# Two-layer transformer trunk with latent, sparse and retention attention

A Trainium2 kernel in Tile, and a series of changes to it. Each change is traced through the code, then its result is given.

The kernel runs two layers over 512 tokens: normalisation, three kinds of attention joined in `mix`, an output projection and a squared-ReLU MLP, with channels on the partitions. TensorE multiplies values split into a high and a low part, accumulating in PSUM tags of 3, 3 and 2 slots, while ScalarE and VectorE evacuate and, with GpSimd, split and rotate, and DMAs load weights and move rows. Probabilities and values meet late: `push` keeps up to `LAG` = 4 `pv_step` or `dsa_pv` closures pending, so each product is issued four scores after its own score, or at an earlier `flush`. SBUF tiles share slots by tag (g, x, u, qk, p, v), and tracked dependencies order every read and write. A slot passes to the next tile of its tag once all accesses to the old tile are done.

## The inputs

The reference program's inputs, by name, type and shape:

~~~text
x: float32 [1, 512, 1024]
g_mix: float32 [2, 1024]
w_in: float32 [2, 1024, 2760]
g_q: float32 [2, 768]
w_uq: float32 [2, 768, 768]
g_kv: float32 [2, 256]
w_ukv: float32 [2, 256, 1024]
g_ret: float32 [2, 256]
w_out: float32 [2, 1024, 1024]
g_mlp: float32 [2, 1024]
w_ff1: float32 [2, 1024, 4096]
w_ff2: float32 [2, 4096, 1024]
g_final: float32 [1024]
~~~

## The kernel

This version passes the check below.

~~~python
from collections import deque
import numpy as np
import concourse.bass as bass
import concourse.tile as tile
from concourse import mybir
from concourse._compat import with_exitstack
F32 = mybir.dt.float32
FR = mybir.dt.float32r
BF = mybir.dt.bfloat16
AF = mybir.ActivationFunctionType
ALU = mybir.AluOpType
AX = mybir.AxisListType
P = 128
T = 512
NB = 4
DEPTH = 2
KD = 8
EPS = 1e-6
LAG = 4
TOPN = 6
PEB = 3
GB = 17
PB = 6
HP_W = 100
HP_E = 60
LP_T = 200
FT = 1
WB = 4
TOPK = 128
NEG = -1e30
GONE = -3e38
IDX_SCALE = (8 ** -0.5) * (32 ** -0.5)
A_SCALE = 96 ** -0.5
B_SCALE = 64 ** -0.5
G_MIX, G_MLP, G_Q, G_KV, G_RET, G_LAYER = 0, 8, 16, 22, 24, 26
G_FIN = DEPTH * G_LAYER
T_C64, T_S64, T_C32, T_S32, T_CM, T_SM, T_RQ, T_RK = 0, 1, 2, 3, 4, 5, 6, 10
@with_exitstack
def trunk_kernel(ctx, tc, xT, gains, win, wtk, wuq, wukv, wout, wff1, wff2, tabs, cf, cb, outT):
    nc = tc.nc
    PS = bass.MemoryType.PSUM
    one = ctx.enter_context(tc.tile_pool(name="one", bufs=1))
    sb = ctx.enter_context(tc.tile_pool(name="sb", bufs=1))
    pp = ctx.enter_context(tc.tile_pool(name="pp", bufs=1, space=PS))
    dp = ctx.enter_context(tc.tile_pool(name="dp", bufs=1, space=bass.MemoryType.DRAM))
    xd = [dp.tile([P, T], F32, name=f"xd{k}") for k in range(KD)]
    count = {"n": 0, "w": 0}
    def nm(s):
        count["n"] += 1
        return f"{s}_{count['n']}"
    def S(tag, bufs, shape=None, dt=F32):
        return sb.tile(shape or [P, T], dt, tag=tag, bufs=bufs, name=nm(tag))
    def g_(dt=F32, shape=None):
        return S("g", GB, shape, dt)
    def x_():
        return S("x", 8)
    def u_(dt=FR):
        return S("u", 16, None, dt)
    def qk_():
        return S("qk", 8, [P, 2, T], FR)
    def p_():
        return S("p", PB, [P, 2, T], FR)
    def v_(shape):
        return S("v", 4, shape, FR)
    def tiny(w, tag="tiny", bufs=8, dt=F32):
        return sb.tile([P, w], dt, tag=tag, bufs=bufs, name=nm(tag))
    def mm_ps():
        return pp.tile([P, T], F32, tag="mm", bufs=3, name=nm("mm"))
    def sc_ps():
        return pp.tile([P, T], F32, tag="sc", bufs=3, name=nm("sc"))
    def o_ps():
        return pp.tile([P, T], F32, tag="o", bufs=2, name=nm("o"))
    def R(ap):
        return ap.bitcast(F32)
    def mm(out, lhsT, rhs, start, stop):
        nc.tensor.matmul(out, lhsT, rhs, start=start, stop=stop)
    def mm3(out, ah, al, bh, bl, start, stop):
        mm(out, ah, bh, start, False)
        mm(out, ah, bl, False, False)
        mm(out, al, bh, False, stop)
    nc.scalar.preload_act_table_set("natural_log_exp_and_others")
    gn = one.tile([P, G_FIN + 8], F32, name="gn")
    nc.sync.dma_start(gn, gains)
    x = [x_() for k in range(KD)]
    for k in range(KD):
        nc.sync.dma_start(x[k], xT[k])
    cft = one.tile([P, 640], F32, name="cft")
    nc.sync.dma_start(cft, cf)
    ident, cmq, m01, blk = cft[:, 0:128], cft[:, 128:256], cft[:, 256:512], cft[:, 512:640]
    cbt = one.tile([P, 1024], BF, name="cbt")
    nc.sync.dma_start(cbt, cb)
    id4, cq256, ck256 = cbt[:, 0:512], cbt[:, 512:768], cbt[:, 768:1024]
    idb = cbt[:, 0:128]
    ones = one.tile([P, 1], F32, name="ones")
    nc.gpsimd.memset(ones, 1.0)
    epst = one.tile([P, 1], F32, name="epst")
    nc.gpsimd.memset(epst, EPS)
    def gcol(i):
        return gn[:, i : i + 1]
    mode = {"hi": "a", "lo": "v"}
    def copy_fr(out, src, eng):
        if eng == "a":
            nc.scalar.activation(out, src, AF.Copy)
        elif eng == "p":
            nc.gpsimd.tensor_scalar(out, src, 1.0, 1.0, op0=ALU.mult, op1=ALU.mult)
        else:
            nc.vector.tensor_copy(out, src)
    def wchunk(src, width, parts=2):
        with tc.high_priority(HP_W):
            return wchunk_(src, width, parts)
    def wchunk_(src, width, parts):
        raw = S("wr", 2, [P, 1024])[:, :width]
        nc.sync.dma_start(raw, src)
        res = []
        w = width // parts
        for c in range(parts):
            hi, lo = S("wh", WB, None, FR)[:, :w], S("wl", WB, None, FR)[:, :w]
            rc = raw[:, c * w : (c + 1) * w]
            n = count["w"]
            count["w"] += 1
            copy_fr(hi, rc, mode["hi"][n % len(mode["hi"])])
            if mode["lo"][n % len(mode["lo"])] == "v":
                nc.vector.tensor_sub(lo, rc, R(hi))
            else:
                nc.gpsimd.tensor_sub(lo, rc, R(hi))
            res.append((hi, lo))
        return res
    def gemm(wsrc, kk, acts):
        kk = list(kk)
        parts = 2 if len(kk) > 2 else 1
        ch = wchunk(wsrc, len(kk) * P, parts)
        out = mm_ps()
        per = len(kk) // parts
        for j, k in enumerate(kk):
            ah, al = acts[k]
            h, l = ch[j // per]
            js = slice(j % per * P, j % per * P + P)
            mm3(out, h[:, js], l[:, js], ah, al, j == 0, j == len(kk) - 1)
        return out
    def split(src, hi, lo, eng="a"):
        copy_fr(hi, src, eng)
        nc.vector.tensor_sub(lo, src, R(hi))
    def rsqrt4(v, w):
        l = tiny(w)
        nc.scalar.activation(l, v, AF.Ln)
        y = tiny(w)
        nc.scalar.activation(y, l, AF.Exp, scale=-0.5)
        a = tiny(w)
        nc.vector.tensor_mul(a, y, y)
        nc.vector.tensor_mul(a, a, v)
        nc.vector.tensor_scalar(a, a, -0.5, 1.5, op0=ALU.mult, op1=ALU.add)
        nc.vector.tensor_mul(y, y, a)
        return y
    def stats(ss, dim, r2=None):
        ps = sc_ps()
        for b in range(NB):
            mm(ps[:, b : b + 1], ss[:, b * P : (b + 1) * P], ones, True, True)
        v = tiny(4)
        if r2 is None:
            nc.vector.tensor_scalar(v, ps[:, :4], 1.0 / dim, EPS, op0=ALU.mult, op1=ALU.add)
        else:
            nc.vector.scalar_tensor_tensor(v, ps[:, :4], 1.0 / dim, r2, op0=ALU.mult, op1=ALU.mult)
            nc.vector.tensor_scalar(v, v, EPS, None, op0=ALU.add)
        return rsqrt4(v, 4)
    def bcast(y, out):
        ps = sc_ps()
        for b in range(NB):
            nc.tensor.transpose(ps[:, b * P : (b + 1) * P], y[:, b : b + 1].to_broadcast([P, P]), ident)
        nc.scalar.activation(out, ps, AF.Copy)
    def sumsq_add(ss, src, first):
        if first:
            nc.scalar.activation(ss, src, AF.Square)
        else:
            s = g_()
            nc.scalar.activation(s, src, AF.Square)
            nc.gpsimd.tensor_add(ss, ss, s)
    def make_u(xk, gc):
        uh, ul = u_(), u_()
        nc.scalar.activation(uh, xk, AF.Copy, scale=gc)
        nc.vector.scalar_tensor_tensor(ul, xk, gc, R(uh), op0=ALU.mult, op1=ALU.subtract)
        return uh, ul
    def table(i):
        t = g_()
        nc.sync.dma_start(t, tabs[i])
        return t
    def rope(z, ct, st, swaps):
        zs = g_()
        for dst, src in swaps:
            nc.sync.dma_start(zs[dst], z[src])
        nc.gpsimd.tensor_mul(z, z, ct)
        nc.gpsimd.tensor_mul(zs, zs, st)
        nc.vector.tensor_add(z, z, zs)
        return z
    half = [(slice(0, 64), slice(64, 128)), (slice(64, 128), slice(0, 64))]
    odd = [(slice(0, P, 2), slice(1, P, 2)), (slice(1, P, 2), slice(0, P, 2))]
    mixed = []
    for r0, w in ((0, 32), (64, 16), (96, 16)):
        mixed.append((slice(r0, r0 + w), slice(r0 + w, r0 + 2 * w)))
        mixed.append((slice(r0 + w, r0 + 2 * w), slice(r0, r0 + w)))
    k8 = list(range(8))
    ss = S("ss", 1)
    for k in range(KD):
        if k == 0:
            nc.scalar.activation(ss, x[0], AF.Square)
        else:
            s = g_()
            nc.scalar.activation(s, x[k], AF.Square)
            nc.vector.tensor_add(ss, ss, s)
    pend = deque()
    pvs = {}
    def push(f):
        pend.append(f)
        while len(pend) > LAG:
            pend.popleft()()
    def flush():
        while pend:
            pend.popleft()()
    def pv_step(i, ph, pl, vh, vl, done):
        q0 = P * min(i, 2)
        if i == 0:
            pvs["o"], pvs["l"], pvs["h"] = o_ps(), vl, ph
        o = pvs["o"]
        mm(o[:, q0:], vh, ph, i == 0, False)
        mm(o[:, q0:], vh, pl, False, False)
        if i > 0:
            mm(o[:, q0:], vl, ph, False, False)
        if i == NB - 1:
            mm(o, pvs["l"], pvs["h"], False, True)
            done(o)
    def recip(y, s):
        nc.scalar.activation(y, s, AF.Ln)
        nc.scalar.activation(y, y, AF.Exp, scale=-1.0)
        nc.gpsimd.tensor_mul(s, s, y)
    xsrc = xT
    for l in range(DEPTH):
        G0 = l * G_LAYER
        mode.update(hi="a", lo="vvp")
        u = [make_u(x[k], gcol(G0 + G_MIX + k)) for k in range(KD)]
        rtok = tiny(4, "rtok", 2)
        y = stats(ss, 1024)
        nc.vector.tensor_copy(rtok, y)
        rb = g_()
        bcast(rtok, rb)
        def win_tile(n):
            return gemm(win[l, n], k8, u)
        def scaled(ps):
            z = g_()
            with tc.high_priority(HP_E):
                nc.vector.tensor_mul(z, ps, rb)
            return z
        z = scaled(win_tile(0))
        z = rope(z, table(T_CM), table(T_SM), mixed)
        kmh, kml = S("km", 2, None, FR), S("km", 2, None, FR)
        split(z, kmh, kml)
        kst = g_(FR, [96, T])
        nc.sync.dma_start(R(kst[0:32]), R(kmh[96:128]))
        nc.sync.dma_start(R(kst[32:64]), R(kmh[96:128]))
        nc.sync.dma_start(R(kst[64:96]), R(kml[96:128]))
        nc.gpsimd.memset(R(kmh[96:97]), -1.0)
        ct, st = table(T_C32), table(T_S32)
        qst = []
        for t in range(2):
            z = rope(scaled(win_tile(1 + t)), ct, st, half)
            qh, ql = g_(FR), g_(FR)
            split(z, qh, ql)
            s = v_([96, 4, 384])
            nc.sync.dma_start(R(s[0:32]), R(qh[:, P:]))
            nc.sync.dma_start(R(s[32:64]), R(ql[:, P:]))
            nc.sync.dma_start(R(s[64:96]), R(qh[:, P:]))
            qst.append(s)
        vth, vtl = v_([P, NB, 384]), v_([P, NB, 384])
        nc.gpsimd.memset(R(vth[:, :, 0:64]), 1.0)
        nc.gpsimd.memset(R(vtl[:, :, 0:64]), 0.0)
        wtok = tiny(32, "wtok", 1)
        tps = [mm_ps(), mm_ps(), o_ps(), o_ps()]
        for c in range(3):
            nk = min(3, KD - 3 * c)
            for j, (h_, l_) in enumerate(wchunk(wtk[l, c][:, : nk * 328], nk * 328, nk)):
                k = 3 * c + j
                ah, al = u[k]
                for b in range(NB):
                    bs = slice(b * P, (b + 1) * P)
                    mm3(tps[b][:, :328], ah[:, bs], al[:, bs], h_, l_, k == 0, k == KD - 1)
        for b in range(NB):
            o = tps[b]
            z = g_()
            with tc.high_priority(HP_E):
                nc.scalar.activation(z[:, :328], o[:, :328], AF.Copy, scale=rtok[:, b : b + 1])
            nc.vector.tensor_scalar(wtok[:, b * 8 : b * 8 + 8], z[:, 320:328], IDX_SCALE, None, op0=ALU.mult)
            mu = tiny(4)
            zv = z[:, 64:320].rearrange("p (h d) -> p h d", h=4)
            nc.vector.tensor_reduce(mu, zv, axis=AX.X, op=ALU.add)
            nc.vector.tensor_scalar(mu, mu, 1.0 / 64, None, op0=ALU.mult)
            nc.vector.tensor_sub(zv, zv, mu.rearrange("p (h o) -> p h o", o=1).to_broadcast([P, 4, 64]))
            split(z[:, :320], vth[:, b, 64:384], vtl[:, b, 64:384])
        mix = [(None, None)] * 8
        fill_top, fill_ret = deque(), deque()
        maskadd = [cq256, None, None, None]
        accs = [None]
        for j in range(1, NB):
            n = P * (j + 1)
            acc = g_()[:, :n]
            for h in range(8):
                ps = sc_ps()[:, :n]
                mm(ps, qst[h // 4][:, h % 4, (j - 1) * P : j * P], kst[:, :n], True, True)
                r = g_()[:, :n]
                nc.scalar.activation(r, ps, AF.Relu)
                wcol = wtok[:, j * 8 + h : j * 8 + h + 1]
                if h == 0:
                    nc.vector.tensor_scalar(acc, r, wcol, None, op0=ALU.mult)
                else:
                    nc.vector.scalar_tensor_tensor(acc, r, wcol, acc, op0=ALU.mult, op1=ALU.add)
            nc.vector.tensor_add(acc[:, j * P :], acc[:, j * P :], cmq)
            accs.append(acc)
        def top_round(j):
            with tc.high_priority(-LP_T):
                m8 = tiny(8, "m8", 6)
                nc.vector.max(m8, accs[j])
                nc.vector.match_replace(out=accs[j], in_to_replace=m8, in_values=accs[j], imm_value=GONE)
        def top_mask(j):
            ma = S(f"ma{j}", 1, [P, P * (j + 1)], BF)
            nc.vector.tensor_scalar(ma, accs[j], -2e38, NEG, op0=ALU.is_gt, op1=ALU.mult)
            maskadd[j] = ma
        for _ in range(TOPK // 8):
            for j in range(1, NB):
                fill_top.append((top_round, j))
        for j in range(1, NB):
            fill_top.append((top_mask, j))
        def filler(n_top, n_ret):
            for q, n in ((fill_top, n_top), (fill_ret, n_ret)):
                for _ in range(n):
                    if q:
                        f, *a = q.popleft()
                        f(*a)
        rqk = []
        sgs = [None, None]
        rts = [None, None]
        def rq_tile(pr, base, tb):
            z = rope(scaled(win_tile(base + pr)), table(tb + 2 * pr), table(tb + 2 * pr + 1), odd)
            a = qk_()
            split(z, a[:, 0], a[:, 1])
            rqk.append(a)
        def ret_score(pr, e, i):
            rq, rk = rqk[2 * pr], rqk[2 * pr + 1]
            rows = slice(64 * e, 64 * e + 64)
            q0 = P * min(i, 2)
            n = T - q0
            ps = sc_ps()[:, :n]
            ks = slice(i * P, (i + 1) * P)
            mm3(ps, rk[rows, 0, ks], rk[rows, 1, ks], rq[rows, 0, q0:], rq[rows, 1, q0:], True, True)
            pt = p_()[:, :, :n]
            ph, pl = pt[:, 0], pt[:, 1]
            split(ps, ph, pl)
            w = P if i < 3 else 2 * P
            mb = m01[:, 2 * P - w :].rearrange("p (o n) -> p o n", o=1).to_broadcast([P, 2, w])
            nc.gpsimd.tensor_mul(pt[:, :, :w], R(pt[:, :, :w]), mb)
            cs = slice(128 + P * pr, 256 + P * pr)
            push(lambda: pv_step(i, ph, pl, vth[:, i, cs], vtl[:, i, cs], lambda o: ret_done(pr, e, o)))
        def ret_done(pr, e, o):
            rows = slice(64 * e, 64 * e + 64)
            if e == 0:
                rts[pr] = g_()
            rt = rts[pr]
            nc.scalar.activation(rt[rows], o[rows], AF.Copy)
            if e == 0:
                return
            sg = sgs[pr]
            sq = g_()
            nc.scalar.activation(sq, rt, AF.Square)
            ps = sc_ps()
            mm(ps, blk, sq, True, True)
            yv = g_()
            nc.scalar.activation(yv, ps, AF.Ln, bias=epst)
            nc.scalar.activation(yv, yv, AF.Exp, scale=-0.5)
            nc.gpsimd.tensor_mul(sq, yv, yv)
            nc.vector.scalar_tensor_tensor(sq, ps, EPS, sq, op0=ALU.add, op1=ALU.mult)
            nc.gpsimd.tensor_scalar(sq, sq, -0.5, 1.5, op0=ALU.mult, op1=ALU.add)
            nc.gpsimd.tensor_mul(yv, yv, sq)
            nc.vector.scalar_tensor_tensor(rt, rt, gcol(G0 + G_RET + pr), yv, op0=ALU.mult, op1=ALU.mult)
            nc.gpsimd.tensor_mul(rt, rt, sg)
            mh, ml = g_(FR), g_(FR)
            split(rt, mh, ml)
            mix[6 + pr] = (mh, ml)
        dq = []
        def aq_tile(t):
            a = (qk_(), qk_())
            dq.append(a)
            nc.gpsimd.memset(R(a[0][64:96]), 0.0)
            z = rope(scaled(win_tile(9 + t)), table(T_C64), table(T_S64), half)
            qh, ql = g_(FR), g_(FR)
            split(z, qh, ql)
            nc.sync.dma_start(R(a[0][0:64]), R(qh))
            nc.sync.dma_start(R(a[1][0:64]), R(ql))
        def rg_tile(pr):
            sg = scaled(win_tile(7 + pr))
            e = g_()
            nc.vector.tensor_scalar(e, sg, -80.0, -1.0, op0=ALU.max, op1=ALU.mult)
            nc.scalar.activation(e, e, AF.Exp)
            nc.gpsimd.tensor_scalar(e, e, 1.0, 1.0, op0=ALU.mult, op1=ALU.add)
            nc.vector.reciprocal(e, e)
            nc.gpsimd.tensor_mul(sg, sg, e)
            sgs[pr] = sg
        class LowRank:
            def __init__(self, n0, cnt, gc, dim):
                self.n0, self.cnt, self.gc, self.dim = n0, cnt, gc, dim
                self.raws = []
                self.s2 = None
            def tile(self, t):
                if t == 0:
                    self.s2 = S("ss", 1)
                ps = win_tile(self.n0 + t)
                z = x_()
                nc.scalar.activation(z, ps, AF.Copy)
                sumsq_add(self.s2, z, t == 0)
                self.raws.append(z)
            def factor(self):
                r2 = tiny(4)
                nc.vector.tensor_mul(r2, rtok, rtok)
                y = stats(self.s2, self.dim, r2)
                f = tiny(4)
                nc.vector.tensor_mul(f, y, rtok)
                self.fb = g_()
                bcast(f, self.fb)
            def convert(self):
                res = []
                for t in range(self.cnt):
                    z = self.raws[t]
                    nc.vector.scalar_tensor_tensor(z, z, gcol(self.gc + t), self.fb, op0=ALU.mult, op1=ALU.mult)
                    h_, l_ = u_(), u_()
                    split(z, h_, l_, "a")
                    res.append((h_, l_))
                return res
        rq_tile(0, 3, T_RQ)
        filler(FT, 0)
        rq_tile(0, 5, T_RK)
        filler(FT, 0)
        for e in range(2):
            for i in range(NB):
                fill_ret.append((ret_score, 0, e, i))
        rq_tile(1, 3, T_RQ)
        filler(FT, 1)
        rq_tile(1, 5, T_RK)
        filler(FT, 1)
        for e in range(2):
            for i in range(NB):
                fill_ret.append((ret_score, 1, e, i))
        for t in range(2):
            rg_tile(t)
            filler(FT, 1)
        for t in range(2):
            aq_tile(t)
            filler(FT, 1)
        kv = LowRank(11, 2, G0 + G_KV, 256)
        for t in range(2):
            kv.tile(t)
            filler(FT, 1)
        kv.factor()
        cq = LowRank(13, 6, G0 + G_Q, 768)
        for t in range(6):
            cq.tile(t)
            filler(FT, 1)
        filler(0, 16)
        flush()
        cq.factor()
        kvn = kv.convert()
        uq = cq.convert()
        aug = [96, 32]
        rrow = [slice(64, 96), slice(0, 32)]
        krows = [slice(0, 97), slice(0, 128)]
        prow = [slice(0, 96), slice(0, 128)]
        mk = [(qk_(), qk_()) for _ in range(2)]
        mq = {}
        for e in range(2):
            if e:
                nc.gpsimd.memset(R(mk[e][0][32:64]), 0.0)
                nc.gpsimd.memset(R(mk[e][1][32:64]), 0.0)
            nc.gpsimd.memset(R(mk[e][0][aug[e] : aug[e] + 1]), -1.0)
            for i, km in enumerate((kmh, kml)):
                for pr in range(2):
                    nc.sync.dma_start(R(mk[e][i][rrow[e], pr]), R(km[64:96]))
        vv = []
        wk = []
        def round_head(rd):
            vh, vl = v_([P, NB, 2, 192]), v_([P, NB, 2, 192])
            for pr in range(2):
                nc.gpsimd.memset(R(vh[:, :, pr, 64:128]), 1.0)
                nc.gpsimd.memset(R(vl[:, :, pr, 64:128]), 0.0)
            vv.append((vh, vl))
            z = g_()
            ps = gemm(wuq[l, 4 + rd], range(6), uq)
            nc.scalar.activation(z, ps, AF.Copy)
            z = rope(z, table(T_C32), table(T_S32), half)
            rh, rl = g_(FR), g_(FR)
            split(z, rh, rl)
            wk.append((rh, rl))
            ((wkh, wkl),) = wchunk(wukv[l, rd][:, 512:], 512, 1)
            for b in range(NB):
                ps = mm_ps()[:, :256]
                for k in range(2):
                    ah, al = kvn[k]
                    vs = slice(k * 256, 256 + k * 256)
                    mm3(ps, ah[:, b * P : (b + 1) * P], al[:, b * P : (b + 1) * P], wkh[:, vs], wkl[:, vs],
                        k == 0, k == 1)
                dsth = vh[:, b].rearrange("p r (e d) -> p r e d", e=3)[:, :, 0:3:2]
                dstl = vl[:, b].rearrange("p r (e d) -> p r e d", e=3)[:, :, 0:3:2]
                src = ps.rearrange("p (r e d) -> p r e d", r=2, e=2)
                nc.scalar.activation(dsth, src, AF.Copy)
                nc.vector.tensor_sub(dstl, src, R(dsth))
        def pair_q(gp):
            rd, pr = divmod(gp, 2)
            psq = gemm(wuq[l, gp], range(6), uq)
            psk = gemm(wukv[l, rd][:, pr * 256 : pr * 256 + 256], range(2), kvn)
            for e in range(2):
                mq[gp, e] = q = (S("x", 8, None, FR), S("x", 8, None, FR))
                for i in range(2):
                    if e:
                        nc.gpsimd.memset(R(q[i][32:64]), 0.0)
                    nc.sync.dma_start(R(q[i][rrow[e]]), R(wk[rd][i][2 * pr + e : 128 : 4]))
            mtp = tiny(8)
            for e in range(2):
                rows = slice(64 * e, 64 * e + 64)
                q = mq[gp, e]
                split(psq[rows], q[0][rows], q[1][rows])
                split(psk[rows], mk[e][0][rows, pr], mk[e][1][rows, pr])
                kr = prow[e]
                ps = sc_ps()
                for j in range(2):
                    o = ps[:, 256 * j : 256 * j + 256]
                    mm(o, q[0][kr, j * P : (j + 1) * P], mk[e][0][kr, pr, :256], True, False)
                    if j == 0:
                        mm(o, idb, cq256, False, True)
                    else:
                        mm(o[:, P:], idb, cq256[:, :P], False, True)
                nc.vector.tensor_reduce(mtp[:, 4 * e : 4 * e + 2],
                                        ps.rearrange("p (j k) -> p j k", j=2), axis=AX.X, op=ALU.max)
                for j in (2, 3):
                    n = P * (j + 1)
                    ps = sc_ps()[:, :n]
                    mm(ps, q[0][kr, j * P : (j + 1) * P], mk[e][0][kr, pr, :n], True, False)
                    mm(ps[:, j * P :], idb, cq256[:, :P], False, True)
                    nc.vector.tensor_reduce(mtp[:, 4 * e + j : 4 * e + j + 1], ps, axis=AX.X, op=ALU.max)
            ps = sc_ps()
            nc.tensor.transpose(ps[0:8, 0:P], mtp, ident)
            mr = sb.tile([16, P], FR, tag="mr", bufs=2, name=nm("mr"))
            nc.scalar.activation(mr[0:8], ps[0:8, 0:P], AF.Copy)
            for e in range(2):
                nc.sync.dma_start(R(mq[gp, e][0][aug[e] : aug[e] + 1]), R(mr[4 * e : 4 * e + 4]))
        oss = {}
        def pair_done(gp, e, o):
            s = oss[gp] if e else g_()
            oss[gp] = s
            nc.scalar.activation(s[64 * e : 64 * e + 64], o[64 - 64 * e : 128 - 64 * e], AF.Copy)
            oss[gp, e] = o
            if e == 0:
                return
            y = g_()
            recip(y, s)
            for e in range(2):
                rows = slice(64 * e, 64 * e + 64)
                nc.vector.tensor_mul(y[rows], oss[gp, e][rows], y[rows])
            nc.vector.scalar_tensor_tensor(s, s, 2.0, y, op0=ALU.subtract, op1=ALU.mult)
            mt_ = qk_()
            mh, ml = mt_[:, 0], mt_[:, 1]
            nc.scalar.activation(mh, s, AF.Copy, scale=-1.0)
            nc.vector.scalar_tensor_tensor(ml, s, -1.0, R(mh), op0=ALU.mult, op1=ALU.subtract)
            mix[gp] = (mh, ml)
        def pair_attn(gp):
            rd, pr = divmod(gp, 2)
            vh, vl = vv[rd]
            for e in range(2):
                qh, ql = mq[gp, e]
                kh, kl = mk[e][0][:, pr], mk[e][1][:, pr]
                kr, k1 = krows[e], prow[e]
                cs = slice(64 * e, 64 * e + 128)
                for i in range(NB):
                    q0 = P * min(i, 2)
                    n = T - q0
                    ks = slice(i * P, (i + 1) * P)
                    ps = sc_ps()[:, :n]
                    mm(ps, kh[kr, ks], qh[kr, q0:], True, False)
                    mm(ps, kh[k1, ks], ql[k1, q0:], False, False)
                    if i < 3:
                        mm(ps[:, :P], idb, ck256[:, P:], False, False)
                    else:
                        mm(ps, idb, ck256, False, False)
                    mm(ps, kl[k1, ks], qh[k1, q0:], False, True)
                    pe = S("pe", PEB)[:, :n]
                    nc.scalar.activation(pe, ps, AF.Exp, scale=A_SCALE)
                    pt = p_()[:, :, :n]
                    ph, pl = pt[:, 0], pt[:, 1]
                    split(pe, ph, pl, "p")
                    push(lambda i=i, ph=ph, pl=pl, e=e, cs=cs: pv_step(
                        i, ph, pl, vh[:, i, pr, cs], vl[:, i, pr, cs], lambda o: pair_done(gp, e, o)))
        def dsa_max():
            mt = tiny(16, "mt", 2)
            mtv = mt.rearrange("p (h j) -> p j h", j=NB)
            for j in range(NB):
                n = max(2, j + 1) * P
                per = T // n
                for h0 in range(0, 4, per):
                    ps = sc_ps()
                    for h in range(h0, h0 + per):
                        o = ps[:, (h - h0) * n : (h - h0 + 1) * n]
                        mm(o, dq[h // 2][0][0:64, h % 2, j * P : (j + 1) * P], kmh[0:64, :n], True, False)
                        mm(o, idb, maskadd[j][:, :n], False, True)
                    nc.vector.tensor_reduce(mtv[:, j, h0 : h0 + per],
                                            ps[:, : per * n].rearrange("p (h k) -> p h k", h=per),
                                            axis=AX.X, op=ALU.max)
            ps = sc_ps()
            nc.tensor.transpose(ps[0:16, 0:P], mt, ident)
            mr = sb.tile([16, P], FR, tag="mr", bufs=2, name=nm("mr"))
            nc.scalar.activation(mr, ps[0:16, 0:P], AF.Copy)
            for t in range(2):
                nc.sync.dma_start(R(dq[t][0][96:97]), R(mr[8 * t : 8 * t + 8]))
        def dsa_all():
            for t in (4, 5):
                mix[t] = (g_(FR), g_(FR))
            dsa_o = [None]
            def dsa_pv(j, i, ph, pl):
                if i == 0:
                    dsa_o[0] = o_ps()
                o = dsa_o[0]
                mm3(o, vth[:, i, 0:128], vtl[:, i, 0:128], ph, pl, i == 0, i == j)
                if i < j:
                    return
                js = slice(j * P, (j + 1) * P)
                hs = slice(64, 128)
                s, y, oh = g_(), g_(), g_()
                nc.scalar.activation(s[hs], o[0:64], AF.Copy)
                recip(y[hs], s[hs])
                nc.vector.tensor_mul(y[hs], o[hs], y[hs])
                nc.vector.scalar_tensor_tensor(s[hs], s[hs], 2.0, y[hs], op0=ALU.subtract, op1=ALU.mult)
                oh = oh.bitcast(FR)
                nc.scalar.activation(oh[hs], s[hs], AF.Copy, scale=-1.0)
                s4 = s[hs].rearrange("p (t e n) -> p t e n", t=2, e=2)
                h4 = oh[hs].rearrange("p (t e n) -> p t e n", t=2, e=2)
                for h in range(4):
                    rows = slice(64 * (h % 2), 64 * (h % 2) + 64)
                    nc.scalar.activation(mix[4 + h // 2][0][rows, js], s4[:, h // 2, h % 2], AF.Copy, scale=-1.0)
                    nc.vector.scalar_tensor_tensor(mix[4 + h // 2][1][rows, js], s4[:, h // 2, h % 2], -1.0,
                                                   R(h4[:, h // 2, h % 2]), op0=ALU.mult, op1=ALU.subtract)
            def dsa_score(j, i):
                js = slice(j * P, (j + 1) * P)
                ps = sc_ps()
                ks = slice(i * P, (i + 1) * P)
                for t in range(2):
                    pt = ps[:, t * 256 : t * 256 + 256]
                    mm(pt, kmh[0:97, ks], dq[t][0][0:97, :, js], True, False)
                    mm(pt, kmh[0:64, ks], dq[t][1][0:64, :, js], False, False)
                    mm(pt, maskadd[j][:, ks], id4[:, :256], False, False)
                    mm(pt, kml[0:64, ks], dq[t][0][0:64, :, js], False, True)
                pe = S("pe", PEB)
                nc.scalar.activation(pe, ps, AF.Exp, scale=B_SCALE)
                pp_ = p_()
                ph, pl = pp_[:, 0], pp_[:, 1]
                split(pe, ph, pl, "p")
                push(lambda: dsa_pv(j, i, ph, pl))
            for j in range(NB):
                for i in range(j + 1):
                    dsa_score(j, i)
        round_head(0)
        pair_q(0)
        pair_q(1)
        filler(TOPN, 0)
        pair_attn(0)
        filler(60, 0)
        dsa_max()
        pair_attn(1)
        dsa_all()
        round_head(1)
        pair_q(2)
        pair_q(3)
        pair_attn(2)
        pair_attn(3)
        flush()
        ss = S("ss", 1)
        x = [x_() for _ in range(KD)]
        for n in range(KD):
            nc.sync.dma_start(x[n], xsrc[n])
        for n in range(KD):
            ps = gemm(wout[l, n], (6, 7, 4, 5, 0, 1, 2, 3), mix)
            nc.vector.tensor_add(x[n], x[n], ps)
            sumsq_add(ss, x[n], n == 0)
        mode.update(hi="ap", lo="v")
        u = [make_u(x[k], gcol(G0 + G_MLP + k)) for k in range(KD)]
        y = stats(ss, 1024)
        y2 = tiny(4)
        nc.vector.tensor_mul(y2, y, y)
        r2b = g_()
        bcast(y2, r2b)
        ss = S("ss", 1)
        for c in range(4):
            act = []
            for f in range(8):
                ps = gemm(wff1[l, c * 8 + f], k8, u)
                r = g_()
                nc.scalar.activation(r, ps, AF.Relu)
                a = qk_()
                nc.scalar.activation(a[:, 0], r, AF.Square)
                nc.gpsimd.tensor_mul(r, r, r)
                nc.vector.tensor_sub(a[:, 1], r, R(a[:, 0]))
                act.append((a[:, 0], a[:, 1]))
            for n in range(KD):
                ps = gemm(wff2[l, c, n], k8, act)
                t = g_()
                nc.vector.tensor_mul(t, ps, r2b)
                if c < 3:
                    nc.gpsimd.tensor_add(x[n], x[n], t)
                else:
                    nc.vector.tensor_add(x[n], x[n], t)
                    if l + 1 < DEPTH:
                        nc.sync.dma_start(xd[n], x[n])
                    sumsq_add(ss, x[n], n == 0)
        xsrc = xd
    y = stats(ss, 1024)
    rbf = g_()
    bcast(y, rbf)
    for k in range(KD):
        t = g_()
        nc.vector.scalar_tensor_tensor(t, x[k], gcol(G_FIN + k), rbf, op0=ALU.mult, op1=ALU.mult)
        nc.sync.dma_start(outT[k], t)
def _constants():
    import ml_dtypes
    def cs(d):
        inv = (10000.0 ** (-np.arange(0, d, 2) / d)).astype(np.float32)
        ang = (np.arange(T, dtype=np.float32)[:, None] * inv[None, :]).astype(np.float64)
        return np.cos(ang).T, np.sin(ang).T
    def block(d, h):
        c, s = (np.repeat(t, h, 0) for t in cs(d))
        return np.concatenate([c, c]), np.concatenate([-s, s])
    def pairs(d):
        c, s = (np.repeat(t, 2, 0) for t in cs(d))
        s = s.copy()
        s[0::2] *= -1
        return c, s
    lg = np.log1p(-np.exp2(-5.0 - np.arange(4, dtype=np.float32)), dtype=np.float32).astype(np.float64)
    pos = np.arange(T, dtype=np.float64)
    tabs = [*block(64, 2), *block(32, 4)]
    for one, two in zip(block(64, 1), block(32, 1)):
        tabs.append(np.concatenate([one, two, two]))
    c64, s64 = pairs(64)
    for sign, scale in ((1.0, 1.0), (-1.0, 64.0 ** -0.5)):
        for pr in range(2):
            dec = [np.exp(sign * pos * lg[2 * pr + e]) * scale for e in range(2)]
            tabs.append(np.concatenate([c64 * dec[0], c64 * dec[1]]))
            tabs.append(np.concatenate([s64 * dec[0], s64 * dec[1]]))
    tabs = np.stack(tabs).astype(np.float32)
    i = np.arange(P)
    ident = np.eye(P)
    cmq = np.where(i[None, :] <= i[:, None], 0.0, NEG)
    c01 = (i[:, None] <= i[None, :]).astype(np.float64)
    m01 = np.concatenate([np.zeros((P, P)), c01], 1)
    blk = np.kron(np.eye(2), np.full((64, 64), 1.0 / 64))
    cf = np.concatenate([ident, cmq, m01, blk], 1).astype(np.float32)
    ckk = np.where(i[:, None] <= i[None, :], 0.0, NEG)
    full = np.full((P, P), NEG)
    cb = np.concatenate([np.tile(ident, (1, 4)), cmq, full, full, ckk], 1).astype(ml_dtypes.bfloat16)
    return tabs, cf, cb
def _pack(w):
    K, N = w.shape
    return w.reshape(K // P, P, N // P, P).transpose(2, 1, 0, 3).reshape(N // P, P, K)
def _heads(cols, d, h):
    return cols.reshape(-1, h, 2, d // 2).transpose(0, 2, 3, 1).reshape(-1)
def _interleave(cols, d):
    return cols.reshape(-1, 2, d // 2).transpose(0, 2, 1).reshape(-1)
def _layout(inputs):
    f = {k: np.ascontiguousarray(np.asarray(v)) for k, v in inputs.items()}
    o = np.cumsum([0, 768, 256, 32, 256, 64, 64, 256, 32, 8, 256, 256, 256, 256])
    cq, ckv, kr, aq, ak, av, qi, ki, wi, rq, rk, rv, rg = [np.arange(o[i], o[i + 1]) for i in range(13)]
    perm = np.concatenate([ak, kr, ki, _heads(qi, 32, 4), _interleave(rq, 64), _interleave(rk, 64), rg,
                           _heads(aq, 64, 2), ckv, cq])
    tperm = np.concatenate([av, rv, wi])
    uqc = np.arange(768).reshape(8, 96)
    uqperm = np.concatenate([uqc[:, :64].reshape(-1), _heads(uqc[:, 64:].reshape(-1), 32, 4)])
    ukc = np.arange(1024).reshape(8, 128)
    kcols, vcols = ukc[:, :64].reshape(-1), ukc[:, 64:].reshape(-1)
    d = {}
    d["xT"] = np.ascontiguousarray(f["x"][0].T).reshape(KD, P, T)
    gs = []
    for l in range(DEPTH):
        for n in ("g_mix", "g_mlp", "g_q", "g_kv", "g_ret"):
            gs.append(f[n][l].reshape(-1, P).T)
    gs.append(f["g_final"].reshape(-1, P).T)
    d["gains"] = np.concatenate(gs, 1)
    L = range(DEPTH)
    d["win"] = np.stack([_pack(f["w_in"][l][:, perm]) for l in L])
    wtk = np.zeros((DEPTH, 9, P, 328), np.float32)
    for l in L:
        wtk[l, :8] = f["w_in"][l][:, tperm].reshape(KD, P, 328)
    d["wtk"] = wtk.reshape(DEPTH, 3, 3, P, 328).transpose(0, 1, 3, 2, 4).reshape(DEPTH, 3, P, 984)
    d["wuq"] = np.stack([_pack(f["w_uq"][l][:, uqperm]) for l in L])
    wk = np.stack([_pack(f["w_ukv"][l][:, kcols]) for l in L]).reshape(DEPTH, 2, 2, P, 256)
    wk = wk.transpose(0, 1, 3, 2, 4).reshape(DEPTH, 2, P, 512)
    wv = np.stack([f["w_ukv"][l][:, vcols].reshape(2, P, 2, 256).transpose(2, 1, 0, 3).reshape(2, P, 512)
                   for l in L])
    d["wukv"] = np.concatenate([wk, wv], 3)
    mo = np.concatenate([np.arange(t * P, (t + 1) * P) for t in (6, 7, 4, 5, 0, 1, 2, 3)])
    d["wout"] = np.stack([_pack(f["w_out"][l][mo]) for l in L])
    d["wff1"] = np.stack([_pack(f["w_ff1"][l]) for l in L])
    d["wff2"] = np.stack([np.stack([_pack(f["w_ff2"][l][c * 1024 : (c + 1) * 1024]) for c in range(4)])
                          for l in L])
    d["tabs"], d["cf"], d["cb"] = _constants()
    return {k: np.ascontiguousarray(v) for k, v in d.items()}
def kernel(**inputs):
    import concourse.bacc as _bacc
    from concourse.bass_utils import run_bass_kernel_spmd as _run
    d = _layout(inputs)
    nc = _bacc.Bacc("TRN2", target_bir_lowering=False, num_devices=1)
    args = {k: nc.dram_tensor("in_" + k, v.shape, mybir.dt.from_np(v.dtype), kind="ExternalInput").ap()
            for k, v in d.items()}
    args["outT"] = nc.dram_tensor("out_t", (KD, P, T), F32, kind="ExternalOutput").ap()
    with tile.TileContext(nc) as tc:
        trunk_kernel(tc, **args)
    r = _run(nc, [{"in_" + k: v for k, v in d.items()}], core_ids=[0])
    return np.ascontiguousarray(r.results[0]["out_t"].reshape(KD * P, T).T).reshape(1, T, KD * P)
~~~

## The check

Each version is built for the chip and then run in the instruction-level simulator with its race detector on. The run must end, and the outputs must be finite and agree with the reference within bounds. A version can fail by a data race (a PSUM bank conflict among them), a semaphore race, a deadlock, NaN or inf, wrong values, a read of memory that it has not written, or a refusal by the build. The simulator fills memory that was never written with NaN and refuses most reads of bytes that still belong to an earlier tile. Tile gives a tile its slot at its first write; tiles of one tag take their slots in the order in which the code first writes them, while other ready work may be reordered; a deadlock over slots is found when the kernel is built.

## Change 1, to the kernel above

~~~diff
--- before.py
+++ after.py
@@ -421,12 +421,12 @@
                 nc.vector.tensor_mul(f, y, rtok)
                 self.fb = g_()
                 bcast(f, self.fb)
-            def convert(self):
+            def convert(self, alloc):
                 res = []
                 for t in range(self.cnt):
                     z = self.raws[t]
                     nc.vector.scalar_tensor_tensor(z, z, gcol(self.gc + t), self.fb, op0=ALU.mult, op1=ALU.mult)
-                    h_, l_ = u_(), u_()
+                    h_, l_ = alloc(FR), alloc(FR)
                     split(z, h_, l_, "a")
                     res.append((h_, l_))
                 return res
@@ -459,11 +459,10 @@
         for t in range(6):
             cq.tile(t)
             filler(FT, 1)
-        filler(0, 16)
-        flush()
+            if t == 0:
+                kvn = kv.convert(g_)
         cq.factor()
-        kvn = kv.convert()
-        uq = cq.convert()
+        uq = cq.convert(u_)
         aug = [96, 32]
         rrow = [slice(64, 96), slice(0, 32)]
         krows = [slice(0, 97), slice(0, 128)]
@@ -480,19 +479,12 @@
                     nc.sync.dma_start(R(mk[e][i][rrow[e], pr]), R(km[64:96]))
         vv = []
         wk = []
-        def round_head(rd):
+        def round_v(rd):
             vh, vl = v_([P, NB, 2, 192]), v_([P, NB, 2, 192])
             for pr in range(2):
                 nc.gpsimd.memset(R(vh[:, :, pr, 64:128]), 1.0)
                 nc.gpsimd.memset(R(vl[:, :, pr, 64:128]), 0.0)
             vv.append((vh, vl))
-            z = g_()
-            ps = gemm(wuq[l, 4 + rd], range(6), uq)
-            nc.scalar.activation(z, ps, AF.Copy)
-            z = rope(z, table(T_C32), table(T_S32), half)
-            rh, rl = g_(FR), g_(FR)
-            split(z, rh, rl)
-            wk.append((rh, rl))
             ((wkh, wkl),) = wchunk(wukv[l, rd][:, 512:], 512, 1)
             for b in range(NB):
                 ps = mm_ps()[:, :256]
@@ -506,10 +498,23 @@
                 src = ps.rearrange("p (r e d) -> p r e d", r=2, e=2)
                 nc.scalar.activation(dsth, src, AF.Copy)
                 nc.vector.tensor_sub(dstl, src, R(dsth))
+        def round_rope(rd):
+            z = g_()
+            ps = gemm(wuq[l, 4 + rd], range(6), uq)
+            nc.scalar.activation(z, ps, AF.Copy)
+            z = rope(z, table(T_C32), table(T_S32), half)
+            rh, rl = g_(FR), g_(FR)
+            split(z, rh, rl)
+            wk.append((rh, rl))
+        def pair_k(gp):
+            rd, pr = divmod(gp, 2)
+            psk = gemm(wukv[l, rd][:, pr * 256 : pr * 256 + 256], range(2), kvn)
+            for e in range(2):
+                rows = slice(64 * e, 64 * e + 64)
+                split(psk[rows], mk[e][0][rows, pr], mk[e][1][rows, pr])
         def pair_q(gp):
             rd, pr = divmod(gp, 2)
             psq = gemm(wuq[l, gp], range(6), uq)
-            psk = gemm(wukv[l, rd][:, pr * 256 : pr * 256 + 256], range(2), kvn)
             for e in range(2):
                 mq[gp, e] = q = (S("x", 8, None, FR), S("x", 8, None, FR))
                 for i in range(2):
@@ -521,7 +526,6 @@
                 rows = slice(64 * e, 64 * e + 64)
                 q = mq[gp, e]
                 split(psq[rows], q[0][rows], q[1][rows])
-                split(psk[rows], mk[e][0][rows, pr], mk[e][1][rows, pr])
                 kr = prow[e]
                 ps = sc_ps()
                 for j in range(2):
@@ -658,17 +662,25 @@
             for j in range(NB):
                 for i in range(j + 1):
                     dsa_score(j, i)
-        round_head(0)
+        round_v(0)
+        pair_k(0)
+        filler(0, 16)
+        flush()
+        round_rope(0)
         pair_q(0)
+        pair_k(1)
         pair_q(1)
         filler(TOPN, 0)
         pair_attn(0)
         filler(60, 0)
         dsa_max()
+        pair_k(2)
+        round_rope(1)
+        pair_q(2)
         pair_attn(1)
         dsa_all()
-        round_head(1)
-        pair_q(2)
+        round_v(1)
+        pair_k(3)
         pair_q(3)
         pair_attn(2)
         pair_attn(3)
@@ -809,7 +821,7 @@
     args = {k: nc.dram_tensor("in_" + k, v.shape, mybir.dt.from_np(v.dtype), kind="ExternalInput").ap()
             for k, v in d.items()}
     args["outT"] = nc.dram_tensor("out_t", (KD, P, T), F32, kind="ExternalOutput").ap()
-    with tile.TileContext(nc) as tc:
+    with tile.TileContext(nc, schedule_with_timeline_sim=True) as tc:
         trunk_kernel(tc, **args)
     r = _run(nc, [{"in_" + k: v for k, v in d.items()}], core_ids=[0])
     return np.ascontiguousarray(r.results[0]["out_t"].reshape(KD * P, T).T).reshape(1, T, KD * P)
~~~

The change moves the kvn tiles to the g tag, splits round_head and pair_q into round_v, round_rope and pair_k, reorders the calls, and schedules with the timeline simulator. Two things are to be checked: whether the g tag's seventeen slots can serve every first write in order while kvn stays live, and whether each pair_k call writes its mk slice between the old pair's last read and the new pair's first.

`kvn = kv.convert(g_)` writes four g tiles, last read by `round_v(1)` and `pair_k(3)`. `round_rope(0)` meets them beside `accs` 3, `mix[6]` and `mix[7]` 4, and its own `z`, two tables and `zs` 4, which is 15. In `dsa_all` g also holds `mix[6]` and `mix[7]` (4), `rh` and `rl` of `round_rope(1)` (2), and `s` of pairs 0 and 1 (2), because `mt_ = qk_()` waits while `mk` and `dq` hold all eight qk slots. That is 12. With both `y` tiles it is 14, so pair 1's steps finish and free the v slots of `vv[0]`.

`dsa_pv` then wants `s, y, oh` and four tiles for `mix[4]` and `mix[5]`, 19 in all. But `round_v(1)`, `pair_k(3)` and the `wk[rd]` DMAs of `pair_q(3)` first-write no g tile, so they run and free six. The remaining demand is 13 of 17.

`pair_k` writes slice `pr`, which is `gp` modulo 2. Slice 0 is rewritten by `pair_k(2)` after `pair_attn(0)` and before `pair_q(2)`; slice 1 by `pair_k(3)` after `pair_attn(1)` and before `pair_q(3)`. The tracked reads hold each write back, so every reader sees its own pair.

Verdict: it passes the check.

Result: the version passed the check.

## Change 2, on top of change 1

~~~diff
--- before.py
+++ after.py
@@ -378,7 +378,7 @@
             nc.gpsimd.tensor_mul(yv, yv, sq)
             nc.vector.scalar_tensor_tensor(rt, rt, gcol(G0 + G_RET + pr), yv, op0=ALU.mult, op1=ALU.mult)
             nc.gpsimd.tensor_mul(rt, rt, sg)
-            mh, ml = g_(FR), g_(FR)
+            mh, ml = u_(), u_()
             split(rt, mh, ml)
             mix[6 + pr] = (mh, ml)
         dq = []
@@ -674,12 +674,12 @@
         pair_attn(0)
         filler(60, 0)
         dsa_max()
+        round_v(1)
         pair_k(2)
         round_rope(1)
+        pair_attn(1)
         pair_q(2)
-        pair_attn(1)
         dsa_all()
-        round_v(1)
         pair_k(3)
         pair_q(3)
         pair_attn(2)
~~~

The change puts the retention outputs mh and ml in the u tag, and issues round_v(1) before pair_attn(1) and pair_q(2) after it. Two things are to be checked: whether mh and ml can obtain u slots beside the u and uq tiles, and whether vh and vl of round_v(1) can obtain v slots at that point in the order of first writes.

`make_u` fills the sixteen u slots, and every `win_tile` up to `cq.tile(5)` reads them. The first `mh, ml` are written when the twelfth push pops the eighth step, after `cq.tile(3)`, so they wait for that last `win_tile`, which needs nothing from them. Then 2 + 12 (`uq`) + 2 make 16, and u holds.

Of the four v slots `vv[0]` has two and `vth`, `vtl` two, all read after `round_v(1)`. Its first memset waits. Its first three `ps` fill the mm slots, since `nc.scalar.activation(dsth, src, AF.Copy)` needs `vh`. The fourth `ps` waits, and behind it the gemm of `round_rope(1)`, so its `z` is never written.

In g order `y` of `pair_done(0, 1)` comes after that `z`. Without `y`, `nc.vector.tensor_mul(y[rows], oss[gp, e][rows], y[rows])` cannot read pair 0's two o tiles, which fill the o tag. Pair 1's `o_ps()` waits, so its steps never read `vv[0]`; `dsa_pv` queues behind the same tag, so `vth` and `vtl` stay. No v slot is ever freed, and the circle is closed.

Verdict: it deadlocks.

Result: the version deadlocked.

~~~text
DeadlockException: Deadlock detected!
Tile v_560_2291 (needed by I-2293, InstMemset from kernel.py::485) is waiting for a slot of tag 'v' of pool 'sb' (bufs=4); all of that tag's slots are held by v_406_1692, v_407_1693, v_78_347, v_79_348.
Tile wr_686_2858 (needed by I-2859, InstDMACopy from kernel.py::113) is waiting for a slot of tag 'wr' of pool 'sb' (bufs=2); all of that tag's slots are held by wr_614_2520, wr_682_2841.
Tile wh_615_2522 (needed by I-2524, InstActivation from kernel.py::103) is waiting for a slot of tag 'wh' of pool 'sb' (bufs=4); all of that tag's slots are held by wh_563_2299, wh_570_2341, wh_575_2359, wh_577_2363.
Tile mm_568_2330 (needed by I-2331, InstMatmult from kernel.py::76) is waiting for a slot of tag 'mm' of pool 'pp' (bufs=3); all of that tag's slots are held by mm_565_2303, mm_566_2312, mm_567_2321.
[cut]
~~~

## Change 3, on top of change 1

~~~diff
--- before.py
+++ after.py
@@ -19,12 +19,13 @@
 LAG = 4
 TOPN = 6
 PEB = 3
-GB = 17
+GB = 13
+TABB = 2
 PB = 6
 HP_W = 100
 HP_E = 60
 LP_T = 200
-FT = 1
+FT = 2
 WB = 4
 TOPK = 128
 NEG = -1e30
@@ -34,7 +35,7 @@
 B_SCALE = 64 ** -0.5
 G_MIX, G_MLP, G_Q, G_KV, G_RET, G_LAYER = 0, 8, 16, 22, 24, 26
 G_FIN = DEPTH * G_LAYER
-T_C64, T_S64, T_C32, T_S32, T_CM, T_SM, T_RQ, T_RK = 0, 1, 2, 3, 4, 5, 6, 10
+T_64, T_32, T_M, T_RQ, T_RK = 0, 1, 2, 3, 5
 @with_exitstack
 def trunk_kernel(ctx, tc, xT, gains, win, wtk, wuq, wukv, wout, wff1, wff2, tabs, cf, cb, outT):
     nc = tc.nc
@@ -180,11 +181,14 @@
         nc.vector.scalar_tensor_tensor(ul, xk, gc, R(uh), op0=ALU.mult, op1=ALU.subtract)
         return uh, ul
     def table(i):
-        t = g_()
+        t = S("tab", TABB, [P, 2, T])
         nc.sync.dma_start(t, tabs[i])
-        return t
-    def rope(z, ct, st, swaps):
-        zs = g_()
+        return t[:, 0], t[:, 1]
+    def zz_():
+        return S("p", PB, [P, 2, T], F32)
+    def rope(zz, tab, swaps):
+        z, zs = zz[:, 0], zz[:, 1]
+        ct, st = tab
         for dst, src in swaps:
             nc.sync.dma_start(zs[dst], z[src])
         nc.gpsimd.tensor_mul(z, z, ct)
@@ -243,13 +247,11 @@
         bcast(rtok, rb)
         def win_tile(n):
             return gemm(win[l, n], k8, u)
-        def scaled(ps):
-            z = g_()
+        def scaled(ps, z):
             with tc.high_priority(HP_E):
-                nc.vector.tensor_mul(z, ps, rb)
+                nc.vector.tensor_mul(z[:, 0] if len(z.shape) == 3 else z, ps, rb)
             return z
-        z = scaled(win_tile(0))
-        z = rope(z, table(T_CM), table(T_SM), mixed)
+        z = rope(scaled(win_tile(0), zz_()), table(T_M), mixed)
         kmh, kml = S("km", 2, None, FR), S("km", 2, None, FR)
         split(z, kmh, kml)
         kst = g_(FR, [96, T])
@@ -257,10 +259,10 @@
         nc.sync.dma_start(R(kst[32:64]), R(kmh[96:128]))
         nc.sync.dma_start(R(kst[64:96]), R(kml[96:128]))
         nc.gpsimd.memset(R(kmh[96:97]), -1.0)
-        ct, st = table(T_C32), table(T_S32)
+        tab = table(T_32)
         qst = []
         for t in range(2):
-            z = rope(scaled(win_tile(1 + t)), ct, st, half)
+            z = rope(scaled(win_tile(1 + t), zz_()), tab, half)
             qh, ql = g_(FR), g_(FR)
             split(z, qh, ql)
             s = v_([96, 4, 384])
@@ -336,7 +338,7 @@
         sgs = [None, None]
         rts = [None, None]
         def rq_tile(pr, base, tb):
-            z = rope(scaled(win_tile(base + pr)), table(tb + 2 * pr), table(tb + 2 * pr + 1), odd)
+            z = rope(scaled(win_tile(base + pr), zz_()), table(tb + pr), odd)
             a = qk_()
             split(z, a[:, 0], a[:, 1])
             rqk.append(a)
@@ -378,7 +380,7 @@
             nc.gpsimd.tensor_mul(yv, yv, sq)
             nc.vector.scalar_tensor_tensor(rt, rt, gcol(G0 + G_RET + pr), yv, op0=ALU.mult, op1=ALU.mult)
             nc.gpsimd.tensor_mul(rt, rt, sg)
-            mh, ml = g_(FR), g_(FR)
+            mh, ml = u_(), u_()
             split(rt, mh, ml)
             mix[6 + pr] = (mh, ml)
         dq = []
@@ -386,13 +388,13 @@
             a = (qk_(), qk_())
             dq.append(a)
             nc.gpsimd.memset(R(a[0][64:96]), 0.0)
-            z = rope(scaled(win_tile(9 + t)), table(T_C64), table(T_S64), half)
+            z = rope(scaled(win_tile(9 + t), zz_()), table(T_64), half)
             qh, ql = g_(FR), g_(FR)
             split(z, qh, ql)
             nc.sync.dma_start(R(a[0][0:64]), R(qh))
             nc.sync.dma_start(R(a[1][0:64]), R(ql))
         def rg_tile(pr):
-            sg = scaled(win_tile(7 + pr))
+            sg = scaled(win_tile(7 + pr), g_())
             e = g_()
             nc.vector.tensor_scalar(e, sg, -80.0, -1.0, op0=ALU.max, op1=ALU.mult)
             nc.scalar.activation(e, e, AF.Exp)
@@ -499,10 +501,10 @@
                 nc.scalar.activation(dsth, src, AF.Copy)
                 nc.vector.tensor_sub(dstl, src, R(dsth))
         def round_rope(rd):
-            z = g_()
+            zz = zz_()
             ps = gemm(wuq[l, 4 + rd], range(6), uq)
-            nc.scalar.activation(z, ps, AF.Copy)
-            z = rope(z, table(T_C32), table(T_S32), half)
+            nc.scalar.activation(zz[:, 0], ps, AF.Copy)
+            z = rope(zz, table(T_32), half)
             rh, rl = g_(FR), g_(FR)
             split(z, rh, rl)
             wk.append((rh, rl))
@@ -515,6 +517,7 @@
         def pair_q(gp):
             rd, pr = divmod(gp, 2)
             psq = gemm(wuq[l, gp], range(6), uq)
+            psk = gemm(wukv[l, rd][:, pr * 256 : pr * 256 + 256], range(2), kvn)
             for e in range(2):
                 mq[gp, e] = q = (S("x", 8, None, FR), S("x", 8, None, FR))
                 for i in range(2):
@@ -526,6 +529,7 @@
                 rows = slice(64 * e, 64 * e + 64)
                 q = mq[gp, e]
                 split(psq[rows], q[0][rows], q[1][rows])
+                split(psk[rows], mk[e][0][rows, pr], mk[e][1][rows, pr])
                 kr = prow[e]
                 ps = sc_ps()
                 for j in range(2):
@@ -756,7 +760,7 @@
             dec = [np.exp(sign * pos * lg[2 * pr + e]) * scale for e in range(2)]
             tabs.append(np.concatenate([c64 * dec[0], c64 * dec[1]]))
             tabs.append(np.concatenate([s64 * dec[0], s64 * dec[1]]))
-    tabs = np.stack(tabs).astype(np.float32)
+    tabs = np.stack(tabs).astype(np.float32).reshape(-1, 2, P, T).transpose(0, 2, 1, 3)
     i = np.arange(P)
     ident = np.eye(P)
     cmq = np.where(i[None, :] <= i[:, None], 0.0, NEG)
@@ -821,7 +825,7 @@
     args = {k: nc.dram_tensor("in_" + k, v.shape, mybir.dt.from_np(v.dtype), kind="ExternalInput").ap()
             for k, v in d.items()}
     args["outT"] = nc.dram_tensor("out_t", (KD, P, T), F32, kind="ExternalOutput").ap()
-    with tile.TileContext(nc, schedule_with_timeline_sim=True) as tc:
+    with tile.TileContext(nc) as tc:
         trunk_kernel(tc, **args)
     r = _run(nc, [{"in_" + k: v for k, v in d.items()}], core_ids=[0])
     return np.ascontiguousarray(r.results[0]["out_t"].reshape(KD * P, T).T).reshape(1, T, KD * P)
~~~

The change loads rope tables in pairs under a tab tag, places rope operands in p and retention outputs in u, cuts g to thirteen slots, raises FT, recomputes psk in pair_q, and drops the timeline-simulator flag. Two things are to be checked: whether thirteen g slots serve all first writes in order, and whether six p slots hold the zz tiles beside the pending pt tiles.

`mh, ml = u_(), u_()`, the tab tag and `zz_()` take the retention outputs and rope operands out of g. The peak before attention is in `ret_done(0, 1)`: `accs` 3, `kvn` 4, `sgs` 2, `rt`, `sq`, `yv`, which is 12. In `dsa_all` g holds `kvn` 4, `rh` and `rl` 2, and `s` of pairs 0 and 1, kept while `mt_` waits for `dq`'s qk slots: 8, or 10 with both `y`. So pair 1's steps finish and free `vv[0]`.

`dsa_pv` wants 7 more, 15 against 13. `round_v(1)`, `pair_k(3)` and `pair_q(3)` read `kvn` and `wk` without first-writing a g tile, so they run and free 6. The demand becomes 9, and g holds.

`push` leaves at most four steps pending, each with one `pt`, and `pvs["h"]` keeps the `pt` of step 0 until step 3: five. The next `pt` makes six, and its push pops a step. A `zz` can take the sixth slot instead, as in `aq_tile(1)`, and the next `pt` then waits until it is emptied; `round_rope(1)` finds pair 0's last four steps pending. A `zz` is emptied by `split` into km, qk or g tiles, which wait on no later p tile, so six slots suffice.

Verdict: it passes the check.

Result: the version passed the check.

## Change 4, on top of change 3

~~~diff
--- before.py
+++ after.py
@@ -517,7 +517,6 @@
         def pair_q(gp):
             rd, pr = divmod(gp, 2)
             psq = gemm(wuq[l, gp], range(6), uq)
-            psk = gemm(wukv[l, rd][:, pr * 256 : pr * 256 + 256], range(2), kvn)
             for e in range(2):
                 mq[gp, e] = q = (S("x", 8, None, FR), S("x", 8, None, FR))
                 for i in range(2):
@@ -529,7 +528,6 @@
                 rows = slice(64 * e, 64 * e + 64)
                 q = mq[gp, e]
                 split(psq[rows], q[0][rows], q[1][rows])
-                split(psk[rows], mk[e][0][rows, pr], mk[e][1][rows, pr])
                 kr = prow[e]
                 ps = sc_ps()
                 for j in range(2):
~~~

The change removes from pair_q the psk gemm and its split into mk, leaving pair_k as the writer of those rows. Two things are to be checked: whether pair_k for each pair is issued before the pair_q and pair_attn that read its mk slice, and whether that slice still holds that pair's keys at every such read.

`pair_k(gp)` multiplies `wukv[l, rd][:, pr * 256 : pr * 256 + 256]` by `kvn` and splits both 64-row halves into `mk[e][0][rows, pr]` and `mk[e][1][rows, pr]`, the product and rows that the removed lines wrote. The calls run `pair_k(0)`, `pair_q(0)`, `pair_k(1)`, `pair_q(1)`, `pair_attn(0)`, then `pair_k(2)`, `pair_q(2)`, `pair_attn(1)`, then `pair_k(3)`, `pair_q(3)`, `pair_attn(2)`, `pair_attn(3)`. Each of the four `pair_k` calls precedes its own readers.

Slice 0 holds pair 0 from `pair_k(0)` to `pair_k(2)`, and `pair_q(0)` and `pair_attn(0)` lie between; pair 2's readers follow. Slice 1 holds pair 1 from `pair_k(1)` to `pair_k(3)`, with `pair_q(1)` and `pair_attn(1)` between; pair 3's readers follow. `pair_attn(1)` runs after `pair_k(2)` but reads slice 1 only.

The steps still pending after a `pair_attn` read `ph`, `pl` and value tiles, not `mk`. Tracked reads make each rewrite wait, and the rotary and `aug` rows, written for both slices before `pair_k(0)`, stay untouched. Every read finds its own pair's keys.

Verdict: it passes the check.

Result: the version passed the check.
